# A change to a kernel

A Trainium2 kernel in Tile for eight cores. Each change is traced through the code before it is run; then its result is given, and at the end why.

## The inputs

From the reference program:

~~~python
D_MODEL = 1024
BATCH = 1
SEQ = 1024
DEPTH = 1
ATTN_W = D_MODEL // 2
N_ATTN_HEADS = 8
HEAD_DIM = ATTN_W // N_ATTN_HEADS
POOL_W = D_MODEL - ATTN_W
POOL_WINDOWS = (2, 4, 8, 16)
POOL_C = POOL_W // len(POOL_WINDOWS)
IN_COLS = 3 * ATTN_W + N_ATTN_HEADS + POOL_W
D_FF = 2816
CONV_W = 3
Q_BLOCK = 128
EPS = 1e-6
kernel_name = "hybrid_fox_pool_convffn_adaln"
_drawn_inputs = setup_float32
def setup_float32(seed: int = 0) -> dict:
    key = jax.random.key(0)
    ks = jax.random.split(key, 18)
    f32 = jnp.float32
    nrm = lambda k, shape, s: jax.random.normal(k, shape, f32) * s
    return {
        "x": nrm(ks[0], (BATCH, SEQ, D_MODEL), 1.0),
        "c": nrm(ks[1], (BATCH, D_MODEL), 1.0),
        "mod_w": nrm(ks[2], (DEPTH, D_MODEL, 6 * D_MODEL), 0.5 * D_MODEL ** -0.5),
        "mod_b": nrm(ks[3], (DEPTH, 6 * D_MODEL), 0.02),
        "norm1_g": 1.0 + nrm(ks[4], (DEPTH, D_MODEL), 0.02),
        "norm2_g": 1.0 + nrm(ks[5], (DEPTH, D_MODEL), 0.02),
        "w_in": nrm(ks[6], (DEPTH, D_MODEL, IN_COLS), D_MODEL ** -0.5),
        "b_f": jax.random.uniform(ks[7], (DEPTH, N_ATTN_HEADS), f32, 1.0, 6.0),
        "pool_w": nrm(ks[8], (DEPTH, len(POOL_WINDOWS), POOL_C, POOL_C), POOL_C ** -0.5),
        "pool_scale": 1.0 + nrm(ks[9], (DEPTH, POOL_W), 0.1),
        "w_out": nrm(ks[10], (DEPTH, ATTN_W + POOL_W, D_MODEL), (ATTN_W + POOL_W) ** -0.5),
        "ffn_up": nrm(ks[11], (DEPTH, D_MODEL, 2 * D_FF), D_MODEL ** -0.5),
        "ffn_conv_w": nrm(ks[12], (DEPTH, CONV_W, 2 * D_FF), CONV_W ** -0.5),
        "ffn_conv_b": nrm(ks[13], (DEPTH, 2 * D_FF), 0.02),
        "ffn_down": nrm(ks[14], (DEPTH, D_FF, D_MODEL), D_FF ** -0.5),
        "final_g": 1.0 + nrm(ks[15], (D_MODEL,), 0.02),
    }
def setup_float32(seed=0):
    import zlib
    import numpy as np
    out = dict(_drawn_inputs(seed))
    spreads = {}
    factors = {'norm1_g': 8.0, 'norm2_g': 8.0, 'pool_scale': 3.004, 'ffn_conv_b': 8.0, 'final_g': 2.855}
    for name, (base, spread) in spreads.items():
        noise = np.random.default_rng([zlib.crc32(name.encode()), seed]).standard_normal(out[name].shape)
        drawn = base * np.exp(spread * noise) if base else spread * noise
        out[name] = __import__('jax').numpy.asarray(drawn.astype(out[name].dtype))
    for name, factor in factors.items():
        out[name] = (out[name] * factor).astype(out[name].dtype)
    return out
def setup_inputs():
    return {k: jnp.asarray(v).astype(jnp.bfloat16) for k, v in setup_float32(0).items()}
~~~

## The kernel

This version passes the check below.

~~~python
import numpy as np
import ml_dtypes
from concourse import mybir
import concourse.bass as bass
from concourse.replica_groups import get_cc_xor_peer_info
BF = mybir.dt.bfloat16
F32 = mybir.dt.float32
A = mybir.AluOpType
AF = mybir.ActivationFunctionType
AX = mybir.AxisListType
G8 = [list(range(8))]
ALL = ("core_a", "core_b", "hbm")
NEG = -1.0e30
EPS = 1e-6
FT = ((0, 128), (128, 128), (256, 96))
def input_shard_spec():
    return {
        "w_out": (None, None, "core_a"),
        "ffn_down": (None, None, "core_a"),
        "final_g": ("core_a",),
    }
def _tables():
    k = np.arange(128)
    eye = np.eye(128, dtype=np.float32)
    sb = np.zeros((128, 384), np.float32)
    sb[:, 0:128] = eye
    sb[:, 128:256] = np.where(k[None, :] > k[:, None], NEG, 0.0)
    sb[:, 256:384] = np.where(k[:, None] > k[None, :], NEG, 0.0)
    sf = np.zeros((128, 384), np.float32)
    sf[:, 0:128] = eye
    sf[:, 128:256] = (k[:, None] <= k[None, :])
    sf[:, 256:384] = 1.0
    pb = np.zeros((8, 128, 272), np.float32)
    pf = np.zeros((8, 128, 10), np.float32)
    for r in range(8):
        w = (2, 4, 8, 16)[r // 2]
        d = k[None, :] - k[:, None]
        inside = (d >= 0) & (d < w)
        pb[r, :, 0:128] = inside / float(w) - eye
        pb[r, :, 128:256] = inside / np.minimum(k + 1, w)[None, :] - eye
        d2 = (k[None, :16] + 128) - k[:, None]
        pb[r, :, 256:272] = (d2 < w) / float(w)
        pf[r, :, 0] = 1.0 - r // 4
        pf[r, :, 1] = r // 4
        pf[r, :, 2 + r % 4] = 1.0
        pf[r, :, 6 + r % 4] = 1.0
    return sb.astype(ml_dtypes.bfloat16), sf, pb.astype(ml_dtypes.bfloat16), pf
def kernel(tc, ins, outs):
    nc = tc.nc
    ET = mybir.EngineType
    with tc.manual_schedule(engines={ET.PE, ET.Activation, ET.DVE, ET.SP, ET.Pool}):
        _body(tc, ins, outs)
def _body(tc, ins, outs):
    nc = tc.nc
    out = outs[0][0]
    n_sb, n_sf, n_pb, n_pf = _tables()
    t_sb = nc.inline_tensor(n_sb)
    t_sf = nc.inline_tensor(n_sf)
    t_pb = nc.inline_tensor(n_pb)
    t_pf = nc.inline_tensor(n_pf)
    SYNC = mybir.DependencyInfo(mybir.DependencyClass.Sync, mybir.DependencyReason.DATA)
    def after(later, earlier):
        tc.add_manual_dep(later.ins, earlier.ins.name, SYNC, reason="load order")
    x = ins["x"][0]
    mod_w = ins["mod_w"][0].rearrange("(k p) f -> p k f", p=128)
    w_in = ins["w_in"][0].rearrange("(k p) f -> p k f", p=128)
    w_out = ins["w_out"][0]
    up = ins["ffn_up"][0].rearrange("(k p) f -> p k f", p=128)
    dma = nc.sync.dma_start
    V, S, P, TE = nc.vector, nc.scalar, nc.gpsimd, nc.tensor
    from contextlib import ExitStack
    with ExitStack() as st:
        sb = st.enter_context(tc.sbuf_pool(name="sb", bufs=1))
        wk = st.enter_context(tc.sbuf_pool(name="wk", bufs=2))
        ps = st.enter_context(tc.psum_pool(name="ps", bufs=1))
        def mm_bank(shape=(128, 512), dtype=F32):
            return ps.tile(list(shape), dtype, name="mm", tag="mm", bufs=8)
        def T(name, shape, dtype=BF, tag=None):
            return sb.tile(list(shape), dtype, name=name, tag=tag or name)
        xn = T("xn", [128, 8, 1024], tag="b16a")
        xv = x.rearrange("(t p) f -> p t f", p=128)
        vec = T("vec", [29, 128])
        mbv = T("mbv", [2, 128])
        cst = T("cst", [128, 384])
        S.dma_start(out=vec[0:8, :], in_=ins["c"][:, :].rearrange("a (k p) -> (a k) p", p=128))
        S.dma_start(out=xn[:, 0, :], in_=xv[:, 0, :])
        S.dma_start(out=vec[8:16, :], in_=ins["norm1_g"][0:1, :].rearrange("a (k p) -> (a k) p", p=128))
        S.preload_act_table_set("natural_log_exp_and_others")
        dma(out=cst[:], in_=t_sb[:, :])
        pid = nc.sync.partition_id()
        mw1 = T("mw1", [128, 8, 256], tag="s4")
        for a in range(2):
            dma(out=mw1[:, 4 * a:4 * a + 4, :], in_=mod_w[:, 4 * a:4 * a + 4, bass.ds(pid * 256, 256)])
        mb = ins["mod_b"][0:1, :]
        dma(out=mbv[:], in_=mb[:, bass.ds(pid * 256, 256)].rearrange("a (k p) -> (a k) p", p=128))
        wvf = T("wvf", [128, 8, 65])
        wvs = T("wvs", [128, 8, 65])
        wus = T("wus", [128, 8, 64])
        wqk = T("wqk", [128, 8, 128])
        bf_b = T("bf_b", [128, 1])
        pwt = T("pwt", [128, 64])
        wug = T("wug", [128, 8, 128], tag="s2a")
        cfs = T("cfs", [128, 384], F32)
        dma(out=xn[:, 1, :], in_=xv[:, 1, :])
        dma(out=wvf[:, :, 0:64], in_=w_in[:, :, bass.ds(pid * 64 + 1024, 64)])
        dma(out=wvf[:, :, 64:65], in_=w_in[:, :, bass.ds(pid + 1536, 1)])
        dma(out=xn[:, 2, :], in_=xv[:, 2, :])
        gate0 = dma(out=xn[:, 3, :], in_=xv[:, 3, :])
        dma(out=bf_b[:], in_=ins["b_f"][0:1, bass.ds(pid, 1)].to_broadcast([128, 1]))
        dma(out=wqk[:, :, 0:64], in_=w_in[:, :, bass.ds(pid * 64, 64)])
        dma(out=wqk[:, :, 64:128], in_=w_in[:, :, bass.ds(pid * 64 + 512, 64)])
        dma(out=cfs[:], in_=t_sf[:, :])
        dma(out=wug[:], in_=w_in[:, :, bass.ds((pid // 2) * 128 + 1544, 128)])
        for t in range(4, 6):
            dma(out=xn[:, t, :], in_=xv[:, t, :])
        dma(out=pwt[:], in_=ins["pool_w"][0][bass.ds(pid // 2, 1), :, bass.ds((pid % 2) * 64, 64)].rearrange("a c d -> (a c) d"))
        for t in range(6, 8):
            dma(out=xn[:, t, :], in_=xv[:, t, :])
        dma(out=vec[24:28, :], in_=mb[:, bass.ds(pid * 512 + 2048, 512)].rearrange("a (k p) -> (a k) p", p=128))
        dma(out=vec[16:24, :], in_=ins["norm2_g"][0:1, :].rearrange("a (k p) -> (a k) p", p=128))
        for a in range(2):
            dma(out=vec[28:29, 64 * a:64 * a + 64], in_=ins["pool_scale"][0:1, bass.ds(pid * 64, 64)])
        cpb = T("cpb", [128, 272])
        dma(out=cpb[:], in_=t_pb[bass.ds(pid, 1), :, :].rearrange("a p f -> (a p) f"))
        cpf = T("cpf", [128, 10], F32)
        dma(out=cpf[:], in_=t_pf[bass.ds(pid, 1), :, :].rearrange("a p f -> (a p) f"))
        mw2 = T("mw2", [128, 8, 512], tag="b8")
        for a in range(2):
            dma(out=mw2[:, 4 * a:4 * a + 4, :], in_=mod_w[:, 4 * a:4 * a + 4, bass.ds(pid * 512 + 2048, 512)])
        wc = T("wc", [128, 8, 512])
        for a in range(2):
            dma(out=wc[64 * a:64 * a + 64, :, :], in_=w_out[512 * a:512 * a + 512, :].rearrange("(r p) f -> p r f", p=64))
        xo = T("xo", [128, 2, 512])
        rbp = pid % 4
        chp = pid // 4
        for h in range(2):
            dma(out=xo[:, h, :], in_=x[bass.ds(rbp * 128 + h * 512, 128), bass.ds(chp * 512, 512)])
        cwn = T("cwn", [8, 352])
        for gv in range(2):
            dma(out=cwn[3 * gv:3 * gv + 3, :], in_=ins["ffn_conv_w"][0][:, bass.ds(pid * 352 + gv * 2816, 352)])
            dma(out=cwn[6 + gv:7 + gv, :], in_=ins["ffn_conv_b"][0:1, bass.ds(pid * 352 + gv * 2816, 352)])
        wup = T("wup", [128, 8, 704])
        for a in range(4):
            for gv in range(2):
                gate2 = dma(out=wup[:, 2 * a:2 * a + 2, gv * 352:(gv + 1) * 352],
                    in_=up[:, 2 * a:2 * a + 2, bass.ds(pid * 352 + gv * 2816, 352)])
                if a == 1 and gv == 0:
                    wup_gate = gate2
        fgb = T("fgb", [128, 512])
        gate1 = dma(out=fgb[:], in_=ins["final_g"][:].unsqueeze(0).to_broadcast([128, 512]))
        wd = T("wd", [128, 3, 8, 512])
        dv = ins["ffn_down"][0].rearrange("(r c) f -> c r f", c=352)
        for i, (o, m) in enumerate(FT):
            for a in range(4):
                dma(out=wd[0:m, i, 2 * a:2 * a + 2, :], in_=dv[o:o + m, 2 * a:2 * a + 2, :])
        ident, maskS, maskT = cst[:, 0:128], cst[:, 128:256], cst[:, 256:384]
        identf, tri, onesf = cfs[:, 0:128], cfs[:, 128:256], cfs[:, 256:384]
        bandm, band0, bandh = cpb[:, 0:128], cpb[:, 128:256], cpb[:, 256:272]
        sel0, sel1, pmask = cpf[:, 0:1], cpf[:, 1:2], cpf[:, 2:10]
        mixg = [T(f"mixg{h}", [128, 8, 128]) for h in range(2)]
        m2g = T("m2g", [128, 8, 4], F32)
        x1g = [[T(f"x1g{h}{e}", [128, 8, 256]) for e in range(2)] for h in range(2)]
        sqg = [T(f"sqg{h}", [128, 8], F32) for h in range(2)]
        fg = [[T(f"fg{h}{i}", [128, 8, 128]) for i in range(3)] for h in range(2)]
        m1g = T("m1g", [128, 8, 2], F32)
        ygt = T("yg", [128, 2, 8, 258], F32, tag="yg")
        yg = [ygt[:, h] for h in range(2)]
        dsts = [ygt, m1g, m2g, *mixg, *x1g[0], *x1g[1], *sqg, *fg[0], *fg[1]]
        block = tc.collective(replica_groups=G8, shared_outs=[d[:] for d in dsts], sems=16)
        zz = T("zz", [128, 512])
        V.memset(zz[:], 0.0)
        cc = block.__enter__()
        s_m1, s_m2, s_mix0, s_mix1, s_x0, s_x1, s_q0, s_q1, s_y0, s_y1, *s_f = cc.sems
        late = {}
        ones_b = T("ones_b", [128, 1])
        V.memset(ones_b[:], 1.0)
        nhalf = T("nhalf", [128, 4], F32)
        P.memset(nhalf[:], -0.5)
        epst = T("epst", [128, 1], F32)
        P.memset(epst[:], EPS)
        qa = T("qa", [67, 1024])
        ka = T("ka", [67, 1024])
        va = T("va", [128, 8, 130])
        ONE2 = 1.0 + 16256.0 / 8388608.0
        def fills():
            P.memset(qa[64:67, :].bitcast(F32), ONE2)
            P.memset(va[:, :, 64:65], 1.0)
            P.memset(yg[0], 0.0)
            P.memset(yg[1], 0.0)
        def gather(dst, src, sem, pattern="R p f -> S p R f"):
            inc = cc.remote_dma_broadcast_einops(dst, src, remote_sem=sem, repeat=pattern)
            cc.wait_inc(sem, inc, acquire=[dst])
        def a2a(dst, src, sem):
            inc = cc.remote_dma_broadcast_einops(dst, src, remote_sem=sem, rearrange="R p S f -> S p R f")
            cc.wait_inc(sem, inc, acquire=[dst])
        def mean_eps(dst, ssq):
            V.tensor_scalar(out=dst, in0=ssq, scalar1=1.0 / 1024.0, scalar2=EPS, op0=A.mult, op1=A.add)
        def warm(n):
            for _ in range(n):
                wp = mm_bank()
                TE.matmul(wp[:], zz[:, 0:128], zz[:], start=True, stop=True)
        warm(5)
        ctp = mm_bank([128, 8], BF)
        TE.transpose(ctp[:], vec[0:8, :], ident[0:8, 0:8])
        cs = T("cs", [128, 8], F32)
        V.tensor_copy(out=cs[:], in_=ctp[:])
        ce = T("ce", [128, 8], F32)
        S.activation(out=ce[:], in_=cs[:], func=AF.Exp, scale=-1.0)
        V.tensor_scalar(out=ce[:], in0=ce[:], scalar1=1.0, scalar2=None, op0=A.add)
        V.reciprocal(out=ce[:], in_=ce[:])
        V.tensor_tensor(out=cs[:], in0=cs[:], in1=ce[:], op=A.mult)
        cact = T("cact", [128, 8, 2])
        V.tensor_copy(out=cact[:, :, 0], in_=cs[:])
        V.tensor_tensor(out=cact[:, :, 1], in0=cs[:], in1=cact[:, :, 0], op=A.subtract)
        def matvec(name, w, n, bias):
            p = mm_bank([128, n, 2])
            for i in range(n):
                for k in range(8):
                    TE.matmul(p[:, i, :], w[:, k, i * 128:(i + 1) * 128], cact[:, k, :], start=(k == 0), stop=(k == 7))
            m = T(name, [128, n], F32)
            first = V.tensor_tensor(out=m[:], in0=p[:, :, 0], in1=bias, op=A.add)
            if name == "m1":
                after(gate0, first)
            return m, V.tensor_tensor(out=m[:], in0=m[:], in1=p[:, :, 1], op=A.add)
        def keep(p, n):
            for _ in range(n):
                TE.matmul(p, zz[:, 0:128], zz[:, 0:p.shape[-1]], start=True, stop=True)
        vecT = T("vecT", [128, 29], F32)
        xT = T("xT", [128, 8, 1024], tag="b16b")
        ssx = T("ssx", [128, 8], F32)
        rsx = T("rsx", [128, 8], F32)
        rhl = T("rhl", [128, 8, 2])
        rsb = T("rsb", [128, 1024], F32)
        def x_tmm(t):
            tp = mm_bank([128, 1024], BF)
            for k in range(8):
                TE.transpose(tp[:, k * 128:(k + 1) * 128], xn[:, t, k * 128:(k + 1) * 128], ident)
            return tp
        def x_tev(t, tp):
            dst = xT[:, :, t * 128:(t + 1) * 128]
            src = tp[:].rearrange("p (k f) -> p k f", k=8)
            if t % 2:
                V.tensor_copy(out=dst, in_=src)
            else:
                S.copy(out=dst, in_=src)
        def x_transpose(t):
            x_tev(t, x_tmm(t))
        def x_gram(t):
            x_gram_b(t, x_gram_a(t))
        def x_gram_a(t):
            gp = mm_bank([128, 128])
            for k in range(8):
                v = xT[:, k, t * 128:(t + 1) * 128]
                TE.matmul(gp[:], v, v, start=(k == 0), stop=(k == 7))
            return gp
        def x_gram_b(t, gp):
            junk = wk.tile([128, 128], BF, name="junk", bufs=2)
            V.scalar_tensor_tensor(out=junk[:], in0=gp[:], scalar=1.0, in1=ident, op0=A.mult, op1=A.mult, accum_out=ssx[:, t:t + 1])
        def x_rstd(h):
            b = slice(4 * h, 4 * h + 4)
            mean_eps(rsx[:, b], ssx[:, b])
            S.activation(out=rsx[:, b], in_=rsx[:, b], func=AF.Ln)
            S.activation(out=rsx[:, b], in_=rsx[:, b], func=AF.Exp, scale=-0.5)
        def x_rstd_b(h):
            b = slice(4 * h, 4 * h + 4)
            V.tensor_copy(out=rhl[:, b, 0], in_=rsx[:, b])
            V.tensor_tensor(out=rhl[:, b, 1], in0=rsx[:, b], in1=rhl[:, b, 0], op=A.subtract)
        def x_rbc(h):
            rp = mm_bank()
            for j in range(4):
                for c in range(2):
                    TE.matmul(rp[:, j * 128:(j + 1) * 128], rhl[:, 4 * h + j, c:c + 1].to_broadcast([128, 128]), ident, start=(c == 0), stop=(c == 1))
            return rp
        def x_rbc_ev(h, rp):
            S.copy(out=rsb[:, h * 512:(h + 1) * 512], in_=rp[:])
        wuT = T("wuT", [128, 8, 128], tag="s2b")
        def pool_weights():
            tp = mm_bank([128, 1024], BF)
            for k in range(8):
                TE.transpose(tp[:, k * 128:(k + 1) * 128], wug[:, k, :], ident)
            return tp
        def pool_weights_a(tp):
            S.copy(out=wuT[:].rearrange("p k f -> p (k f)"), in_=tp[:])
        bu1 = T("bu1", [128, 2])
        bu = T("bu", [128, 64], F32)
        def pool_weights_b():
            bp = mm_bank([128, 1])
            for k in range(8):
                TE.matmul(bp[:], wuT_w(k), sh1[:, k:k + 1], start=(k == 0), stop=(k == 7))
            up_ = mm_bank([128, 8, 64])
            for k in range(8):
                TE.matmul(up_[:, k, :], wuT[:, k, :], pwt[:], start=True, stop=True)
            return bp, up_
        def pool_weights_ev(bp, up_):
            V.tensor_copy(out=bu1[:, 0:1], in_=bp[:])
            V.tensor_tensor(out=bu1[:, 1:2], in0=bp[:], in1=bu1[:, 0:1], op=A.subtract)
            V.tensor_tensor(out=wus[:], in0=up_[:], in1=a1[:].unsqueeze(2).to_broadcast([128, 8, 64]), op=A.mult)
        def pool_bias():
            bq = mm_bank([128, 64])
            for c in range(2):
                TE.matmul(bq[:], bu1[:, c:c + 1].to_broadcast([128, 128]), pwt[:], start=(c == 0), stop=(c == 1))
            V.tensor_copy(out=bu[:], in_=bq[:])
        def wuT_w(k):
            return wug[:, k, :]
        a1 = T("a1", [128, 8], F32)
        sh1 = T("sh1", [128, 8])
        bqk = T("bqk", [128, 1], F32)
        bq8 = T("bq8", [64, 1], F32)
        bvf = T("bvf", [128, 65], F32)
        def bias_qk():
            bqp = mm_bank([128, 1])
            for k in range(8):
                TE.matmul(bqp[:], wqk[:, k, :], sh1[:, k:k + 1], start=(k == 0), stop=(k == 7))
            V.tensor_copy(out=bqk[:], in_=bqp[:])
        def scale_qk():
            for k in range(8):
                if k in (1, 4):
                    S.mul(out=wqk[:, k, :], in_=wqk[:, k, :], mul=a1[:, k:k + 1])
                else:
                    (P if k % 2 else V).tensor_scalar(out=wqk[:, k, :], in0=wqk[:, k, :], scalar1=a1[:, k:k + 1], scalar2=None, op0=A.mult)
            V.tensor_scalar(out=bq8[:], in0=bqk[0:64, :], scalar1=0.125, scalar2=None, op0=A.mult)
        def scale_vf():
            V.tensor_tensor(out=wvs[:], in0=wvf[:], in1=a1[:].unsqueeze(2).to_broadcast([128, 8, 65]), op=A.mult)
        def bias_vf():
            bvp = mm_bank([128, 65])
            for k in range(8):
                TE.matmul(bvp[:], sh1[:, k:k + 1].to_broadcast([128, 128]), wvf[:, k, :], start=(k == 0), stop=(k == 7))
            V.tensor_copy(out=bvf[:], in_=bvp[:])
            V.tensor_tensor(out=bvf[:, 64:65], in0=bvf[:, 64:65], in1=bf_b[:], op=A.add)
        zf = T("zf", [128, 8], F32)
        lf = T("lf", [128, 9], F32)
        pre = T("pre", [128, 8], F32)
        P.memset(lf[:, 0:1], 0.0)
        fs = T("fs", [128, 8, 3])
        def qk_mm(h):
            tok = slice(h * 512, (h + 1) * 512)
            qp = mm_bank()
            for k in range(8):
                TE.matmul(qp[:], wqk[:, k, :], xT[:, k, tok], start=(k == 0), stop=(k == 7))
                if k == 3:
                    forget_b(h)
            forget_c(h)
            return qp
        def qk_evac(h, qp):
            tok = slice(h * 512, (h + 1) * 512)
            qt = wk.tile([128, 512], F32, name="qt", bufs=1)
            V.tensor_tensor(out=qt[:], in0=qp[:], in1=rsb[:, tok], op=A.mult)
            S.activation(out=qa[0:64, tok], in_=qt[0:64, :], func=AF.Identity, bias=bq8[:], scale=0.125)
            V.tensor_scalar(out=ka[0:64, tok], in0=qt[64:128, :], scalar1=bqk[64:128, :], scalar2=None, op0=A.add)
        def project(t, p, w):
            for k in range(8):
                TE.matmul(p[:, t % 4, :], xT[:, k, t * 128:(t + 1) * 128], w[:, k, :], start=(k == 0), stop=(k == 7))
        def scaled(h, p, name, n):
            z = wk.tile([128, 4, n], F32, name=name, tag="act", bufs=3)
            V.tensor_tensor(out=z[:], in0=p[:, :, 0:n], in1=rsx[:, 4 * h:4 * h + 4].unsqueeze(2).to_broadcast([128, 4, n]), op=A.mult)
            return z
        def zf_evac(h, p):
            b = slice(4 * h, 4 * h + 4)
            V.tensor_tensor(out=zf[:, b], in0=p[:, :, 64], in1=rsx[:, b], op=A.mult)
            V.tensor_tensor(out=zf[:, b], in0=zf[:, b], in1=bvf[:, 64:65].to_broadcast([128, 4]), op=A.add)
        def v_evac(h, p):
            b = slice(4 * h, 4 * h + 4)
            z = scaled(h, p, "zv", 64)
            P.tensor_tensor(out=va[:, b, 0:64], in0=z[:], in1=bvf[:, 0:64].unsqueeze(1).to_broadcast([128, 4, 64]), op=A.add)
        def u_mm(h, fill=0):
            p = mm_bank([128, 4, 64])
            keep(p[:].rearrange("p a b -> p (a b)"), fill)
            for t in range(4 * h, 4 * h + 4):
                project(t, p, wus)
            return p
        def u_evac(h, p):
            b = slice(4 * h, 4 * h + 4)
            z = scaled(h, p, "zu", 64)
            P.tensor_tensor(out=va[:, b, 65:129], in0=z[:], in1=bu[:].unsqueeze(1).to_broadcast([128, 4, 64]), op=A.add)
        def forget_a(h):
            b = slice(4 * h, 4 * h + 4)
            mn = wk.tile([128, 4], F32, name="mn")
            na = wk.tile([128, 4], F32, name="na")
            V.scalar_tensor_tensor(out=na[:], in0=zf[:, b], scalar=-1.0, in1=zf[:, b], op0=A.mult, op1=A.max)
            V.tensor_scalar(out=mn[:], in0=zf[:, b], scalar1=0.0, scalar2=None, op0=A.min)
            S.activation(out=na[:], in_=na[:], func=AF.Exp, scale=-1.0)
            S.activation(out=na[:], in_=na[:], func=AF.Ln, bias=1.0)
            return mn, na
        def forget_d(h, mn, na):
            V.tensor_tensor(out=lf[:, 4 * h + 1:4 * h + 5], in0=mn[:], in1=na[:], op=A.subtract)
            n = 4 * h + 4
            V.tensor_tensor_scan(out=pre[:, 0:n], data0=onesf[:, 0:n], data1=lf[:, 0:n], initial=0.0, op0=A.mult, op1=A.add)
        def forget_b(h):
            b = slice(4 * h, 4 * h + 4)
            fp = mm_bank([128, 4])
            TE.matmul(fp[:], tri, lf[:, 4 * h + 1:4 * h + 5], start=True, stop=False)
            TE.matmul(fp[:], onesf, pre[:, b], start=False, stop=True)
            nf = wk.tile([128, 4], F32, name="nf")
            V.tensor_scalar(out=fs[:, b, 0], in0=fp[:], scalar1=-1.0, scalar2=None, op0=A.mult)
            V.scalar_tensor_tensor(out=nf[:], in0=fp[:], scalar=-1.0, in1=fs[:, b, 0], op0=A.mult, op1=A.subtract)
            V.tensor_copy(out=fs[:, b, 1], in_=nf[:])
            V.tensor_tensor(out=fs[:, b, 2], in0=nf[:], in1=fs[:, b, 1], op=A.subtract)
        def forget_c(h):
            tp = mm_bank()
            for j in range(4):
                TE.matmul(tp[64:67, j * 128:(j + 1) * 128], fs[:, 4 * h + j, :], ident, start=True, stop=True)
            S.copy(out=ka[64:67, h * 512:(h + 1) * 512], in_=tp[64:67, :])
        mix = [T(f"mix{h}", [128, 2, 512]) for h in range(2)]
        mneg = T("mneg", [128, 8], F32)
        def pool_part(h):
            pp = mm_bank()
            for j in range(4):
                t = 4 * h + j
                TE.matmul(pp[64:128, j * 128:(j + 1) * 128], va[:, t, 65:129], band0 if t == 0 else bandm, start=True, stop=(t == 0))
                if t > 0:
                    TE.matmul(pp[64:128, j * 128:j * 128 + 16], va[:, t - 1, 65:129], bandh, start=False, stop=True)
            S.activation(out=mix[h][64:128, 0, :], in_=pp[64:128, :], func=AF.Identity, bias=0.0, scale=vecT[64:128, 28:29])
            P.tensor_copy(out=mix[h][64:128, 1, :], in_=mix[h][64:128, 0, :])
        sns = {}
        def s_rows(i, fill=0):
            n = (i + 1) * 128
            sns[i] = []
            mm = mneg[:, i:i + 1]
            if n > 512:
                part = wk.tile([128, 2], F32, name="part", bufs=4)
            for c, c0 in enumerate(range(0, n, 512)):
                c1 = min(n, c0 + 512)
                sn = mm_bank()
                if c == 0:
                    keep(sn[:], fill)
                TE.matmul(sn[:, 0:c1 - c0], qa[:, i * 128:(i + 1) * 128], ka[:, c0:c1], start=True, stop=c1 != n)
                if c1 == n:
                    TE.matmul(sn[:, i * 128 - c0:n - c0], ident, maskS, start=False, stop=True)
                V.tensor_reduce(out=mm if n <= 512 else part[:, c:c + 1], in_=sn[:, 0:c1 - c0], axis=AX.X, op=A.max, negate=True)
                sns[i].append((c0, c1, sn))
            if n > 512:
                V.tensor_tensor(out=mm, in0=part[:, 0:1], in1=part[:, 1:2], op=A.min)
        prs = {}
        at_done = []
        def s_exp(i):
            pr = prs[i] = wk.tile([128, 1024], BF, name="pr", tag="act", bufs=3)
            for c0, c1, sn in sns[i]:
                S.activation(out=pr[:, c0:c1], in_=sn[:, 0:c1 - c0], func=AF.Exp, bias=mneg[:, i:i + 1])
        def p_mm(i):
            tp = mm_bank([128, 8, 128], BF)
            for j in range(i + 1):
                TE.transpose(tp[:, j, :], prs[i][:, j * 128:(j + 1) * 128], ident)
            return tp
        def p_ev(i, tp, eng):
            h = i // 4
            if h not in late:
                late[h] = T(f"pT{h}", [128, 4, 4 * h + 4, 128], tag=("pT0", "b8")[h])
            pT = late[h][:, i % 4, 0:i + 1, :]
            prs[i] = pT
            if eng is V:
                V.tensor_copy(out=pT, in_=tp[:, 0:i + 1, :])
            else:
                S.copy(out=pT, in_=tp[:, 0:i + 1, :])
        def pv_mm(i, pv):
            for j in range(i + 1):
                TE.matmul(pv[:, i % 4, :], prs[i][:, j, :], va[:, j, 0:65], start=(j == 0), stop=(j == i))
        def pv_out(pv):
            rc = wk.tile([128, 4, 1], F32, name="rc")
            V.reciprocal(out=rc[:], in_=pv[:, :, 64:65])
            at = wk.tile([128, 4, 64], BF, name="at")
            at_done.append(V.tensor_tensor(out=at[:], in0=pv[:, :, 0:64], in1=rc[:].to_broadcast([128, 4, 64]), op=A.mult))
            return at
        def attn_mix(h, at):
            tps = [mm_bank([64, 512], BF) for _ in range(2)]
            for tp2 in tps:
                for qi in range(4):
                    TE.transpose(tp2[:, qi * 128:(qi + 1) * 128], at[:, qi, :], ident)
            S.copy(out=mix[h][0:64, 1, :], in_=tps[0][:])
            if h == 0:
                after(wup_gate, at_done[0])
            V.tensor_copy(out=mix[h][0:64, 0, :], in_=tps[1][:])
            a2a(mixg[h][:], mix[h][:].rearrange("p c (r f) -> p (c r) f", r=4), (s_mix0, s_mix1)[h])
        m2v = m2g[:].rearrange("p r i -> p (r i)")
        g1 = T("g1", [128, 4], F32)
        g2 = T("g2", [128, 4], F32)
        g2hl = T("g2hl", [128, 4, 2])
        a2o = T("a2o", [128, 4], F32)
        a2 = T("a2", [128, 8], F32)
        sh2 = T("sh2", [128, 8])
        def mod2():
            lo = wk.tile([128, 4], F32, name="lo")
            l2 = wk.tile([128, 4], F32, name="l2")
            V.tensor_scalar(out=lo[:], in0=m2v[:, 0:4], scalar1=sel0, scalar2=None, op0=A.mult)
            V.scalar_tensor_tensor(out=a2[:], in0=m2v[:, 16:24], scalar=1.0, in1=vecT[:, 16:24], op0=A.add, op1=A.mult)
            V.scalar_tensor_tensor(out=g1[:], in0=m2v[:, 4:8], scalar=sel1, in1=lo[:], op0=A.mult, op1=A.add)
            V.tensor_scalar(out=l2[:], in0=a2[:, 0:4], scalar1=sel0, scalar2=None, op0=A.mult)
            V.tensor_copy(out=sh2[:], in_=m2v[:, 8:16])
            V.scalar_tensor_tensor(out=a2o[:], in0=a2[:, 4:8], scalar=sel1, in1=l2[:], op0=A.mult, op1=A.add)
            l3 = wk.tile([128, 4], F32, name="l3")
            P.tensor_scalar(out=l3[:], in0=m2v[:, 24:28], scalar1=sel0, scalar2=None, op0=A.mult)
            P.tensor_scalar(out=g2[:], in0=m2v[:, 28:32], scalar1=sel1, scalar2=None, op0=A.mult)
            P.tensor_tensor(out=g2[:], in0=g2[:], in1=l3[:], op=A.add)
            P.tensor_copy(out=g2hl[:, :, 0], in_=g2[:])
            P.tensor_tensor(out=g2hl[:, :, 1], in0=g2[:], in1=g2hl[:, :, 0], op=A.subtract)
        def mod2_g2b():
            gp = mm_bank()
            g2b = late["g2b"] = T("g2b", [128, 512], F32, tag="s2a")
            for ct in range(4):
                for c in range(2):
                    TE.matmul(gp[:, ct * 128:(ct + 1) * 128], g2hl[:, ct, c:c + 1].to_broadcast([128, 128]), ident, start=(c == 0), stop=(c == 1))
            S.copy(out=g2b[:], in_=gp[:])
        def x_own():
            xoT = late["xoT"] = T("xoT", [128, 2, 4, 128], tag="s2b")
            for h in range(2):
                tp = mm_bank([128, 4, 128], BF)
                for ct in range(4):
                    TE.transpose(tp[:, ct, :], xo[:, h, ct * 128:(ct + 1) * 128], ident)
                S.copy(out=xoT[:, h, :, :], in_=tp[:])
        x1n = T("x1n", [128, 2, 512], F32, tag="s4")
        x1fs = [None, None]
        def mix_out(h):
            x1f = x1fs[h] = wk.tile([128, 4, 128], F32, name="x1f", bufs=2)
            x1b = wk.tile([128, 4, 128], BF, name="x1b", bufs=2)
            sq = wk.tile([128, 4, 128], BF, name="sq", bufs=2)
            sqs_[h] = sq
            sem = (s_x0, s_x1)[h]
            ops = []
            for ct in range(4):
                op = mm_bank([128, 128])
                for r in range(8):
                    TE.matmul(op[:], wc[:, r, ct * 128:(ct + 1) * 128], mixg[h][:, r, :], start=(r == 0), stop=(r == 7))
                ops.append(op)
            def evac(e):
                two = (2 * e, 2 * e + 1)
                for ct in two:
                    V.scalar_tensor_tensor(out=x1f[:, ct, :], in0=ops[ct][:], scalar=g1[:, ct:ct + 1], in1=late["xoT"][:, h, ct, :], op0=A.mult, op1=A.add)
                for ct in two:
                    V.tensor_scalar(out=x1b[:, ct, :], in0=x1f[:, ct, :], scalar1=a2o[:, ct:ct + 1], scalar2=None, op0=A.mult)
                S.activation(out=sq[:, two[0]:two[1] + 1, :], in_=x1f[:, two[0]:two[1] + 1, :], func=AF.Square)
                inc = cc.remote_dma_broadcast_einops(x1g[h][e][:], x1b[:, 2 * e:2 * e + 2, :].rearrange("p c f -> p (c f)"), remote_sem=sem, repeat="R p f -> S p R f")
                if e:
                    cc.wait_inc(sem, 2 * inc, acquire=[t[:] for t in x1g[h]])
            return evac
        sqs_ = [None, None]
        def mix_sq(h):
            sq = sqs_[h]
            sqp = mm_bank([128, 1])
            for ct in range(4):
                TE.matmul(sqp[:], sq[:, ct, :], ones_b[:], start=(ct == 0), stop=(ct == 3))
            sqs = wk.tile([128, 1], F32, name="sqs")
            V.tensor_copy(out=sqs[:], in_=sqp[:])
            gather(sqg[h][:].unsqueeze(2), sqs[:], (s_q0, s_q1)[h])
        def x1_nat(h):
            tp = mm_bank()
            for ct in range(4):
                TE.transpose(tp[:, ct * 128:(ct + 1) * 128], x1fs[h][:, ct, :], identf)
            S.copy(out=x1n[:, h, :], in_=tp[:])
        def ktile(h, k):
            return x1g[h][k % 4 // 2][:].rearrange("p (c r) (t f) -> p c t r f", c=2, t=2)[:, k // 4, k % 2]
        rbs = [None, None]
        def norm2_a(h):
            s4 = wk.tile([128, 4], F32, name="s4")
            V.tensor_tensor(out=s4[:], in0=sqg[h][:, 0:4], in1=sqg[h][:, 4:8], op=A.add)
            mean_eps(s4[:], s4[:])
            rb16 = rbs[h] = wk.tile([128, 4], BF, name="rb16")
            if h == 0:
                S.activation(out=s4[:], in_=s4[:], func=AF.Ln)
                S.activation(out=rb16[:], in_=s4[:], func=AF.Exp, scale=-0.5)
            else:
                P.tensor_tensor(out=rb16[:], in0=s4[:], in1=nhalf[:], op=A.pow)
        def norm2_b(h):
            rb16 = rbs[h]
            rp = mm_bank()
            for b in range(4):
                TE.matmul(rp[:, b * 128:(b + 1) * 128], rb16[:, b:b + 1].to_broadcast([128, 128]), ident, start=True, stop=True)
            rs = wk.tile([128, 512], BF, name="rs")
            S.copy(out=rs[:], in_=rp[:])
            for k in range(8):
                src = ktile(h, k)
                (P if k >= (4, 6)[h] else V).tensor_tensor(out=src, in0=src, in1=rs[:].rearrange("p (r f) -> p r f", r=4), op=A.mult)
        cwf = T("cwf", [128, 3, 8], F32)
        nb = T("nb", [128, 3, 2], F32)
        cbb = T("cbb", [128, 3, 2], F32)
        def ffn_consts(fill=0):
            cp = mm_bank([128, 3, 8], BF)
            bp = mm_bank([128, 3, 2])
            for i, (o, m) in enumerate(FT):
                TE.transpose(cp[0:m, i, :], cwn[:, o:o + m], ident[0:8, 0:8])
            for i, (o, m) in enumerate(FT):
                for gv in range(2):
                    for k in range(8):
                        TE.matmul(bp[0:m, i, gv:gv + 1], wup[:, k, gv * 352 + o:gv * 352 + o + m], sh2[:, k:k + 1], start=(k == 0), stop=(k == 7))
            return cp, bp
        bps = T("bps", [128, 3, 2], F32)
        def ffn_consts_b(cp, bp):
            at_ = late["a"] = T("a", [128, 3, 2, 1026], tag="b16b")
            for sl, m in ((slice(0, 2), 128), (slice(2, 3), 96)):
                V.tensor_copy(out=cwf[0:m, sl, :], in_=cp[0:m, sl, :])
            for sl, m in ((slice(0, 2), 128), (slice(2, 3), 96)):
                V.tensor_copy(out=bps[0:m, sl, :], in_=bp[0:m, sl, :])
            for sl, m in ((slice(0, 2), 128), (slice(2, 3), 96)):
                n = sl.stop - sl.start
                w = cwf[0:m, sl, :]
                P.tensor_scalar(out=nb[0:m, sl, :], in0=bps[0:m, sl, :], scalar1=-1.0, scalar2=None, op0=A.mult)
                P.tensor_tensor(out=cbb[0:m, sl, :], in0=w[:, :, 0:6:3], in1=w[:, :, 1:6:3], op=A.add)
                P.tensor_tensor(out=cbb[0:m, sl, :], in0=cbb[0:m, sl, :], in1=w[:, :, 2:6:3], op=A.add)
                P.tensor_tensor(out=cbb[0:m, sl, :], in0=cbb[0:m, sl, :], in1=bps[0:m, sl, :], op=A.mult)
                P.tensor_tensor(out=cbb[0:m, sl, :], in0=cbb[0:m, sl, :], in1=w[:, :, 6:8], op=A.add)
                P.tensor_copy(out=at_[0:m, sl, :, 0:2], in_=nb[0:m, sl, :].unsqueeze(3).to_broadcast([m, n, 2, 2]))
        cvs = {}
        def up_mm(h, i, gv, fill=0):
            o, m = FT[i]
            p = mm_bank()
            keep(p[:], fill)
            for k in range(8):
                TE.matmul(p[0:m, :], wup[:, k, gv * 352 + o:gv * 352 + o + m], ktile(h, k), start=(k == 0), stop=(k == 7))
            return p
        def up_part(h, gs, tiles, ks):
            for (i, gv), p in zip(gs, tiles):
                o, m = FT[i]
                for k in ks:
                    TE.matmul(p[0:m, :], wup[:, k, gv * 352 + o:gv * 352 + o + m], ktile(h, k), start=(k == 0), stop=(k == 7))
        def up_conv(h, i, gv, p):
            o, m = FT[i]
            a = late["a"][:, i, gv, :]
            s = 2 + h * 512
            S.copy(out=a[0:m, s:s + 512], in_=p[0:m, :])
            t0 = wk.tile([128, 512], BF, name="t0")
            S.activation(out=t0[0:m, :], in_=p[0:m, :], func=AF.Identity, bias=cbb[0:m, i, gv:gv + 1], scale=cwf[0:m, i, 3 * gv + 2:3 * gv + 3])
            t1 = wk.tile([128, 512], BF, name="t1")
            V.scalar_tensor_tensor(out=t1[0:m, :], in0=a[0:m, s - 1:s + 511], scalar=cwf[0:m, i, 3 * gv + 1:3 * gv + 2], in1=t0[0:m, :], op0=A.mult, op1=A.add)
            t2 = wk.tile([128, 512], BF, name=f"t2{gv}")
            V.scalar_tensor_tensor(out=t2[0:m, :], in0=a[0:m, s - 2:s + 510], scalar=cwf[0:m, i, 3 * gv:3 * gv + 1], in1=t1[0:m, :], op0=A.mult, op1=A.add)
            cvs[gv] = t2
        def up_act(h, i):
            o, m = FT[i]
            th = wk.tile([128, 512], BF, name="th")
            S.activation(out=th[0:m, :], in_=cvs[0][0:m, :], func=AF.Silu)
            at = wk.tile([128, 2, 512], BF, name="act", tag="act", bufs=3)
            V.tensor_tensor(out=at[0:m, 0, :], in0=th[0:m, :], in1=cvs[1][0:m, :], op=A.mult)
            P.tensor_copy(out=at[0:m, 1, :], in_=at[0:m, 0, :])
            a2a(fg[h][i][0:m], at[0:m].rearrange("p c (r f) -> p (c r) f", r=4), s_f[3 * h + i])
        def ffn_up(h, i):
            for gv in range(2):
                up_conv(h, i, gv, up_mm(h, i, gv))
            up_act(h, i)
        CUT = ((0, 320), (320, 192))
        yos = [None, None]
        def down_part(h, e, p, tiles):
            c0, n_ = CUT[e]
            for i in tiles:
                m = FT[i][1]
                for r in range(8):
                    TE.matmul(p[:, 0:n_], fg[h][i][0:m, r, :], wd[0:m, i, r, c0:c0 + n_], start=(i == 0 and r == 0), stop=(i == 2 and r == 7))
        def down_ev(h, e, p):
            c0, n_ = CUT[e]
            c = slice(c0, c0 + n_)
            if e == 0:
                yos[h] = wk.tile([128, 258], F32, name="yo", bufs=2)
                late["x2"] = wk.tile([128, 512], F32, name="x2", bufs=1)
            yo, x2 = yos[h], late["x2"]
            V.tensor_tensor(out=x2[:, c], in0=p[:, 0:n_], in1=late["g2b"][:, c], op=A.mult)
            V.tensor_tensor(out=x2[:, c], in0=x2[:, c], in1=x1n[:, h, c], op=A.add)
            junk = wk.tile([128, 384], BF, name="junk2", bufs=1)
            S.activation(out=junk[:, 0:n_], in_=x2[:, c], func=AF.Square, accum_out=yo[:, 256 + e:257 + e])
            V.tensor_tensor(out=yo[:, c0 // 2:(c0 + n_) // 2].bitcast(BF), in0=x2[:, c], in1=fgb[:, c], op=A.mult)
            if e:
                to_root(h, yo)
        def to_root(h, yo):
            arrivals = {}
            for arm in tc.SwitchCoreId([mybir.EngineType.Pool], n=512):
                rank = arm.logical % 8
                root = arm.logical - rank
                if root not in arrivals:
                    arrivals[root] = sum(get_cc_xor_peer_info(root + r, r, node_id_4=arm.node_id_4).peer_dma_mask.bit_count() for r in range(8))
                to = get_cc_xor_peer_info(arm.logical, rank, node_id_4=arm.node_id_4)
                cc.remote_dma(yg[h][:, rank, :], yo[:], remote_sem=(s_y0, s_y1)[h], pid=to.peer_pid, routing_id=to.peer_routing_id, dma_engine_mask=to.peer_dma_mask)
                if rank == 0:
                    cc.wait_inc((s_y0, s_y1)[h], arrivals[root], acquire=[yg[h]])
        def final(h):
            rs = wk.tile([128, 4], F32, name="rsf")
            V.tensor_reduce(out=rs[:], in_=yg[h][:, :, 256:258].rearrange("p (c r) e -> p r c e", c=2), axis=AX.XY, op=A.add)
            S.activation(out=rs[:], in_=rs[:], func=AF.Ln, scale=1.0 / 1024.0, bias=epst[:])
            S.activation(out=rs[:], in_=rs[:], func=AF.Exp, scale=-0.5)
            for n, r in enumerate((0, 4, 1, 5, 2, 6, 3, 7)):
                y = yg[h][:, r, 0:256].bitcast(BF)
                o = late["o"][:, h, r % 4, r // 4, :]
                if r in (2, 6):
                    S.mul(out=o, in_=y, mul=rs[:, r % 4:r % 4 + 1])
                else:
                    V.tensor_scalar(out=o, in0=y, scalar1=rs[:, r % 4:r % 4 + 1], scalar2=None, op0=A.mult)
                t = h * 512 + (r % 4) * 128
                if n < 2:
                    dma(out=out[t:t + 128, (r // 4) * 512:(r // 4) * 512 + 512], in_=o)
                elif n % 2:
                    dma(out=out[t:t + 128, :], in_=late["o"][:, h, r % 4, :, :].rearrange("p c f -> p (c f)"))
        warm(6)
        btp = mm_bank([128, 2], BF)
        TE.transpose(btp[:], mbv[:], ident[0:2, 0:2])
        mbT = T("mbT", [128, 2], F32)
        V.tensor_copy(out=mbT[:], in_=btp[:])
        m1, m1w = matvec("m1", mw1, 2, mbT[:])
        gather(m1g[:], m1[:], s_m1)
        fills()
        x_transpose(0)
        vtp = mm_bank([128, 16], BF)
        TE.transpose(vtp[:], vec[0:16, :], ident[0:16, 0:16])
        V.tensor_copy(out=vecT[:, 0:16], in_=vtp[:])
        x_transpose(1)
        x_gram(0)
        warm(2)
        x_transpose(2)
        gp1 = x_gram_a(1)
        m1v = m1g[:].rearrange("p r i -> p (r i)")
        V.scalar_tensor_tensor(out=a1[:], in0=m1v[:, 8:16], scalar=1.0, in1=vecT[:, 8:16], op0=A.add, op1=A.mult)
        V.tensor_copy(out=sh1[:], in_=m1v[:, 0:8])
        scale_vf()
        vp0 = mm_bank([128, 4, 65])
        project(0, vp0, wvs)
        project(1, vp0, wvs)
        x_gram_b(1, gp1)
        tp3 = x_tmm(3)
        x_tev(3, tp3)
        project(2, vp0, wvs)
        gp2 = x_gram_a(2)
        bias_vf()
        x_gram_b(2, gp2)
        bias_qk()
        gp3 = x_gram_a(3)
        scale_qk()
        x_gram_b(3, gp3)
        x_rstd(0)
        project(3, vp0, wvs)
        pw0 = pool_weights()
        x_rstd_b(0)
        zf_evac(0, vp0)
        rp = x_rbc(0)
        mn, na = forget_a(0)
        x_rbc_ev(0, rp)
        v_evac(0, vp0)
        forget_d(0, mn, na)
        pool_weights_a(pw0)
        qp = qk_mm(0)
        tp4 = x_tmm(4)
        pw = pool_weights_b()
        qk_evac(0, qp)
        x_tev(4, tp4)
        tp5 = x_tmm(5)
        TE.transpose((vtp := mm_bank([128, 29], BF))[:], vec[:, :], ident[0:29, 0:29])
        pool_weights_ev(*pw)
        for i in range(4):
            s_rows(i)
            s_exp(i)
        V.tensor_copy(out=vecT[:, 16:29], in_=vtp[:, 16:29])
        up0 = u_mm(0)
        pool_bias()
        u_evac(0, up0)
        pt = [p_mm(0), p_mm(1)]
        p_ev(0, pt[0], V)
        p_ev(1, pt[1], V)
        m2, m2w = matvec("m2", mw2, 4, vecT[:, 24:28])
        gather(m2g[:], m2[:], s_m2)
        pt = p_mm(2)
        p_ev(2, pt, S)
        pt = p_mm(3)
        p_ev(3, pt, V)
        tp6 = x_tmm(6)
        pv = mm_bank([128, 4, 65])
        for i in range(4):
            pv_mm(i, pv)
        x_tev(6, tp6)
        pool_part(0)
        at0 = pv_out(pv)
        gp4 = x_gram_a(4)
        attn_mix(0, at0)
        x_tev(5, tp5)
        tp7 = x_tmm(7)
        S.copy(out=xT[:, :, 896:1024], in_=tp7[:].rearrange("p (k f) -> p k f", k=8))
        x_gram_b(4, gp4)
        gp6 = x_gram_a(6)
        gp5 = x_gram_a(5)
        x_gram_b(6, gp6)
        x_gram_b(5, gp5)
        mod2()
        vp1 = mm_bank([128, 4, 65])
        for t in range(4, 7):
            project(t, vp1, wvs)
        x_own()
        x_gram(7)
        project(7, vp1, wvs)
        x_rstd(1)
        x_rstd_b(1)
        zf_evac(1, vp1)
        mn, na = forget_a(1)
        ev = mix_out(0)
        ev(0)
        rp = x_rbc(1)
        x_rbc_ev(1, rp)
        forget_d(1, mn, na)
        ev(1)
        v_evac(1, vp1)
        qp = qk_mm(1)
        mix_sq(0)
        wd_gate = cc.last_trigger
        after(gate1, wd_gate)
        up1 = u_mm(1, 2)
        qk_evac(1, qp)
        u_evac(1, up1)
        s_rows(4)
        s_exp(4)
        norm2_a(0)
        s_rows(5)
        s_rows(6)
        cp, bp = ffn_consts()
        norm2_b(0)
        s_exp(5)
        p0, p1 = mm_bank(), mm_bank()
        gs = ((0, 0), (0, 1))
        s_rows(7)
        ffn_consts_b(cp, bp)
        up_part(0, gs, (p0, p1), range(4))
        p_ev(4, p_mm(4), S)
        s_exp(6)
        p_ev(5, p_mm(5), S)
        up_part(0, gs, (p0, p1), range(4, 8))
        s_exp(7)
        p_ev(6, p_mm(6), V)
        S.preload_act_table_set("silu_and_others")
        pv = mm_bank([128, 4, 65])
        pv_mm(4, pv)
        pv_mm(5, pv)
        pv_mm(6, pv)
        p_ev(7, p_mm(7), V)
        p2 = mm_bank()
        up_part(0, ((1, 0),), (p2,), range(4))
        pool_part(1)
        pv_mm(7, pv)
        up_part(0, ((1, 0),), (p2,), range(4, 8))
        at1 = pv_out(pv)
        attn_mix(1, at1)
        p3 = up_mm(0, 1, 1)
        up_conv(0, 0, 0, p0)
        x1_nat(0)
        ev = mix_out(1)
        ev(0)
        ev(1)
        p4 = mm_bank()
        up_part(0, ((2, 0),), (p4,), range(6))
        mix_sq(1)
        up_part(0, ((2, 0),), (p4,), range(6, 8))
        up_conv(0, 0, 1, p1)
        up_act(0, 0)
        up_conv(0, 1, 0, p2)
        p5 = up_mm(0, 2, 1)
        mod2_g2b()
        x1_nat(1)
        norm2_a(1)
        up_conv(0, 1, 1, p3)
        norm2_b(1)
        up_act(0, 1)
        up_conv(0, 2, 0, p4)
        up_conv(0, 2, 1, p5)
        up_act(0, 2)
        ffn_up(1, 0)
        ffn_up(1, 1)
        ffn_up(1, 2)
        S.preload_act_table_set("natural_log_exp_and_others")
        late["o"] = T("o", [128, 2, 4, 2, 512], tag="b16a")
        for h in range(2):
            for e in range(2):
                d = mm_bank()
                down_part(h, e, d, (0, 1, 2))
                down_ev(h, e, d)
        final(0)
        final(1)
        block.__exit__(None, None, None)
~~~

## The check

Each version is built for the chip and then run in the instruction-level simulator with its race detector on. The run must end, and the outputs must be finite and agree with the reference within bounds. A version can fail by a data race, a semaphore race, a deadlock, NaN or inf, wrong values, a read of memory that it has not written, or a refusal by the build. The simulator fills memory that was never written with NaN and refuses most reads of bytes that still belong to an earlier tile. Tile gives a tile its slot at its first write; tiles of one tag take their slots in the order in which the code first writes them, while other ready work may be reordered; a deadlock over slots is found when the kernel is built.

## Change 1, to the kernel above

~~~diff
--- before.py
+++ after.py
@@ -550,24 +550,26 @@
         rbs = [None, None]
         def norm2_a(h):
             s4 = wk.tile([128, 4], F32, name="s4")
-            V.tensor_tensor(out=s4[:], in0=sqg[h][:, 0:4], in1=sqg[h][:, 4:8], op=A.add)
-            mean_eps(s4[:], s4[:])
+            P.tensor_tensor(out=s4[:], in0=sqg[h][:, 0:4], in1=sqg[h][:, 4:8], op=A.add)
+            P.tensor_scalar(out=s4[:], in0=s4[:], scalar1=1.0 / 1024.0, scalar2=EPS, op0=A.mult, op1=A.add)
             rb16 = rbs[h] = wk.tile([128, 4], BF, name="rb16")
             if h == 0:
                 S.activation(out=s4[:], in_=s4[:], func=AF.Ln)
                 S.activation(out=rb16[:], in_=s4[:], func=AF.Exp, scale=-0.5)
             else:
                 P.tensor_tensor(out=rb16[:], in0=s4[:], in1=nhalf[:], op=A.pow)
-        def norm2_b(h):
+        def norm2_b(h, fill=0):
             rb16 = rbs[h]
             rp = mm_bank()
+            keep(rp[:], fill)
             for b in range(4):
                 TE.matmul(rp[:, b * 128:(b + 1) * 128], rb16[:, b:b + 1].to_broadcast([128, 128]), ident, start=True, stop=True)
-            rs = wk.tile([128, 512], BF, name="rs")
+            rs = rbs[h] = wk.tile([128, 512], BF, name="rs")
             S.copy(out=rs[:], in_=rp[:])
-            for k in range(8):
+        def norm2_mul(h, eng, ks):
+            for k in ks:
                 src = ktile(h, k)
-                (P if k >= (4, 6)[h] else V).tensor_tensor(out=src, in0=src, in1=rs[:].rearrange("p (r f) -> p r f", r=4), op=A.mult)
+                eng.tensor_tensor(out=src, in0=src, in1=rbs[h][:].rearrange("p (r f) -> p r f", r=4), op=A.mult)
         cwf = T("cwf", [128, 3, 8], F32)
         nb = T("nb", [128, 3, 2], F32)
         cbb = T("cbb", [128, 3, 2], F32)
@@ -583,11 +585,12 @@
             return cp, bp
         bps = T("bps", [128, 3, 2], F32)
         def ffn_consts_b(cp, bp):
-            at_ = late["a"] = T("a", [128, 3, 2, 1026], tag="b16b")
             for sl, m in ((slice(0, 2), 128), (slice(2, 3), 96)):
                 V.tensor_copy(out=cwf[0:m, sl, :], in_=cp[0:m, sl, :])
             for sl, m in ((slice(0, 2), 128), (slice(2, 3), 96)):
                 V.tensor_copy(out=bps[0:m, sl, :], in_=bp[0:m, sl, :])
+        def ffn_consts_c():
+            at_ = late["a"] = T("a", [128, 3, 2, 1026], tag="b16b")
             for sl, m in ((slice(0, 2), 128), (slice(2, 3), 96)):
                 n = sl.stop - sl.start
                 w = cwf[0:m, sl, :]
@@ -793,41 +796,51 @@
         mix_sq(0)
         wd_gate = cc.last_trigger
         after(gate1, wd_gate)
-        up1 = u_mm(1, 2)
+        cp, bp = ffn_consts()
         qk_evac(1, qp)
-        u_evac(1, up1)
-        s_rows(4)
-        s_exp(4)
-        norm2_a(0)
+        ffn_consts_b(cp, bp)
+        s_rows(4, 3)
         s_rows(5)
         s_rows(6)
-        cp, bp = ffn_consts()
+        norm2_a(0)
         norm2_b(0)
+        norm2_mul(0, P, range(3))
+        up1 = u_mm(1)
+        s_exp(4)
+        s_rows(7)
+        ffn_consts_c()
+        t4 = p_mm(4)
         s_exp(5)
         p0, p1 = mm_bank(), mm_bank()
         gs = ((0, 0), (0, 1))
-        s_rows(7)
-        ffn_consts_b(cp, bp)
-        up_part(0, gs, (p0, p1), range(4))
-        p_ev(4, p_mm(4), S)
+        up_part(0, gs, (p0, p1), range(2))
         s_exp(6)
-        p_ev(5, p_mm(5), S)
-        up_part(0, gs, (p0, p1), range(4, 8))
+        u_evac(1, up1)
+        norm2_mul(0, P, (3,))
+        p_ev(4, t4, V)
+        t5 = p_mm(5)
+        p_ev(5, t5, V)
         s_exp(7)
-        p_ev(6, p_mm(6), V)
+        norm2_mul(0, V, range(4, 8))
         S.preload_act_table_set("silu_and_others")
+        t6 = p_mm(6)
+        up_part(0, gs, (p0, p1), range(2, 4))
+        p_ev(6, t6, V)
         pv = mm_bank([128, 4, 65])
         pv_mm(4, pv)
         pv_mm(5, pv)
+        t7 = p_mm(7)
+        p_ev(7, t7, V)
+        pool_part(1)
+        up_part(0, gs, (p0, p1), range(4, 7))
         pv_mm(6, pv)
-        p_ev(7, p_mm(7), V)
+        pv_mm(7, pv)
+        at1 = pv_out(pv)
+        up_part(0, gs, (p0, p1), range(7, 8))
         p2 = mm_bank()
-        up_part(0, ((1, 0),), (p2,), range(4))
-        pool_part(1)
-        pv_mm(7, pv)
-        up_part(0, ((1, 0),), (p2,), range(4, 8))
-        at1 = pv_out(pv)
+        up_part(0, ((1, 0),), (p2,), range(2))
         attn_mix(1, at1)
+        up_part(0, ((1, 0),), (p2,), range(2, 8))
         p3 = up_mm(0, 1, 1)
         up_conv(0, 0, 0, p0)
         x1_nat(0)
@@ -845,8 +858,10 @@
         mod2_g2b()
         x1_nat(1)
         norm2_a(1)
+        norm2_b(1, 6)
+        norm2_mul(1, P, (6, 7))
+        norm2_mul(1, V, range(6))
         up_conv(0, 1, 1, p3)
-        norm2_b(1)
         up_act(0, 1)
         up_conv(0, 2, 0, p4)
         up_conv(0, 2, 1, p5)
~~~

### Trace

1. The hunks in order.
 - `norm2_a`: the sum and the mean/eps step move from V to P, on `sqg[h]` and `s4` (SBUF, [128,4] fp32).
 - `norm2_b`: takes `fill`, stores `rs` in `rbs[h]`, and loses its multiply loop, which becomes `norm2_mul(h, eng, ks)` on the `x1g` tiles.
 - `ffn_consts_b` is split. The tile `a` (tag `b16b`, shared with `xT`) and the P arithmetic become `ffn_consts_c`.
 - First-half block: `ffn_consts` moves up, `u_mm(1)`/`u_evac(1)` move down, `s_rows(7)` and `p_mm(4)` are issued earlier, all four `p_ev` run on V, and `up_part` is cut finer. This touches tag `mm` (8 banks), tag `act` (3 slots), `part` (4) and `va`.
 - Second half: `norm2_b(1, 6)` and its multiplies go before `up_conv(0, 1, 1, p3)`.

2. Pool operands in `norm2_a`. `sqg[h]` and `s4` are SBUF fp32, so the Trainium skill's ban on GpSimd touching PSUM is not met. The chain `s4 = sum`, then in-place mult/add, stays on equal partitions, so no core reads partitions written by another, which is the case the Trainium skill's GPSIMD page warns of; Tile also tracks the dependency. `sqg[h]` is acquired by the wait in `gather`, which `mix_sq(h)` issues before `norm2_a(h)` in both halves. For h=0 the `Ln`/`Exp` pair still precedes the `silu_and_others` preload. This closes.

3. Does `rbs[h]` carry the right tile? `norm2_a` sets it to `rb16`. `norm2_b` takes `rb16 = rbs[h]` first, uses it in four matmuls, then sets `rbs[h]` to `rs`. Every `norm2_mul(h, ...)` call follows `norm2_b(h)`. `rs` has 2 slots (wk default) and two tiles are made, so `rs` of h=0 lives safely until V's multiplies. The `keep` fills are whole matmuls with start and stop into `rp`, and the later four start=True matmuls overwrite all 512 columns.

4. Is each `ktile` multiplied exactly once, and before its read? For h=0: P does 0..2, then 3, and V does 4..7, eight in all. Reads: `up_part(..., range(2))` follows P's 0..2; `range(2, 4)` follows P's 3; `range(4, 7)` and `range(7, 8)` follow V's 4..7. `p2` takes `range(2)` then `range(2, 8)`, after all of them. For h=1: P 6, 7 and V 0..5, with the readers in `ffn_up(1, ...)` later. start falls at k=0 and stop at k=7, once per tile. p0, p1 and p2 are separate banks, so no `first_mm` in another tile clears their bits. No gap remains.

5. Tag `b16b`: could `a` be first written while `xT` still has readers? The last `xT` reader is now `u_mm(1)` through `project(t, p, wus)`. `ffn_consts_c()` comes two calls after `s_exp(4)`, hence after `u_mm(1)` in code. Its first write is `P.tensor_copy(out=at_[...0:2])`, which waits for PE to finish `u_mm(1)`. `xT` is first written far earlier, in `x_transpose(0)`, so the order is xT, then a. `late["a"]` is first used in `up_conv(0, 0, 0, p0)`, later. `u_mm(1)` itself waits for nothing behind `ffn_consts_c` on P: it needs `wus`, `xT` and a bank. Closed.

6. `ffn_consts` moved up. It reads `sh2` (written in `mod2()`, before), `cwn`, and `wup`. The `wup` loads on SP wait through `after(wup_gate, at_done[0])` for V's first `pv_out`, long past. `gate1`, which waits for the trigger in `mix_sq(0)`, sits on SP behind the `wup` loads, so it cannot hold them. `ffn_consts_b` fills `cwf` and `bps` on V before `ffn_consts_c` reads them.

7. PSUM banks, counted as tiles live in program order.
 - After `qk_mm(1)` and `mix_sq(0)`: qp. `ffn_consts` makes 3. `qk_evac` and `ffn_consts_b` free all three.
 - `s_rows(4, 3)` takes 2 (columns 0-512, 512-640); `s_rows(5)` 2 more and `s_rows(6)` 2 more: 6. `norm2_b` makes 7, and the S copy drops it to 6. `up1`: 7. `s_exp(4)`: 5. `s_rows(7)`: 7. `t4`: 8.
 - `s_exp(5)`: 6. First writes of p0 and p1: 8. `s_exp(6)`: 6. `u_evac`: 5. `p_ev(4)`: 4. t5 makes 5, then 4. `s_exp(7)`: 2.
 - t6 gives 3; with pv, after `p_ev(6)`, 3; t7 4; the pool bank 4; later p2 and two `tps` give 5.
 The peak is exactly 8, twice. Does either ninth demand appear? `t4` needs `s_exp(4)` done, and p0/p1 need `s_exp(5)` done; both are earlier on S and depend only on earlier `s_rows`. No cycle.

8. Tag `act`, 3 slots, first-write order: zv1, pr4, pr5, pr6, zu1, pr7. After zv1 is consumed, pr4..pr6 fill all three. zu1, written by V in `u_evac(1)`, needs pr4 released by `p_mm(4)`, which PE issues before. pr7 needs zu1 released by P's add, or pr5 by `p_mm(5)`; both precede `s_exp(7)` in code, and `p_mm(5)` needs pr5, a bank (step 7) and the PE work issued before it. Had `t4` stayed below `u_evac(1)`, V would wait on something behind it; it does not. The `part` tag holds tiles for i=4..7, four in four slots.

9. `va` and attention. `pool_part(1)` reads `va[:, 3..7, 65:129]`; `u_evac(1)` writes 4..7 earlier, and `u_evac(0)` wrote 3. `pv_mm(4)`, `pv_mm(5)` follow `p_ev(4)`, `p_ev(5)`; `pv_mm(6)`, `pv_mm(7)` follow `p_ev(6)`, `p_ev(7)`. `prs[i]` is read as `pr` by `p_mm(i)` before `p_ev` replaces it. `pv_out` follows all four. `pT1` takes the `b8` slot from `mw2`, last read by `matvec("m2", ...)`.

10. Second half. `norm2_b(1, 6)` adds `rp` while p3, p4, p5, gp and tp may be live: six banks. P's `norm2_a(1)` waits for `sqg[1]`, which every core sends in `mix_sq(1)`, earlier than its own `norm2_a(1)`, so cores do not wait in a ring. The collective order, `mix_sq(0)`, `attn_mix(1)`, `mix_out(1)`, `mix_sq(1)`, `up_act`, is unchanged, and no semaphore count changes.

11. Weighing: no step leaves a fault. The tightest places are the two 8-bank peaks, closed by `s_exp(4)` and `s_exp(5)`, and the first write of `a` over `xT`, closed by `u_mm(1)` standing before `ffn_consts_c()`. The forecast is that the version passes.

Verdict before the run: it passes the check (chance of passing: 88 in 100).

### Result

The version passed the check.

## Why change 1 passed

A near version deadlocked:

~~~text
concourse.bass_interp.DeadlockException: Deadlock detected!
Tile a_1040 (needed by I-1050, InstTensorCopy from kernel.py::601) is waiting for a slot of tag 'b16b' of pool 'sb' (bufs=1); all of that tag's slots are held by xT_247.
If the tiles on a line above must be live at the same time, raise bufs= for their tag or give some of them another tag.
Core 0, ins I-1051, InstTensorScalarPtr from kernel.py::596 deadlocked waiting for instruction I-1050, InstTensorCopy from kernel.py::601 to start in instruction I-1051
Core 0, ins I-1052, InstTensorTensor from kernel.py::597 deadlocked waiting for instruction I-1051, InstTensorScalarPtr from kernel.py::596 to start in instruction I-1052
[cut]
~~~

From that version to this one:

~~~diff
--- before.py
+++ after.py
@@ -586,9 +586,10 @@
         bps = T("bps", [128, 3, 2], F32)
         def ffn_consts_b(cp, bp):
-            at_ = late["a"] = T("a", [128, 3, 2, 1026], tag="b16b")
             for sl, m in ((slice(0, 2), 128), (slice(2, 3), 96)):
                 V.tensor_copy(out=cwf[0:m, sl, :], in_=cp[0:m, sl, :])
             for sl, m in ((slice(0, 2), 128), (slice(2, 3), 96)):
                 V.tensor_copy(out=bps[0:m, sl, :], in_=bp[0:m, sl, :])
+        def ffn_consts_c():
+            at_ = late["a"] = T("a", [128, 3, 2, 1026], tag="b16b")
             for sl, m in ((slice(0, 2), 128), (slice(2, 3), 96)):
                 n = sl.stop - sl.start
@@ -808,4 +809,5 @@
         s_exp(4)
         s_rows(7)
+        ffn_consts_c()
         t4 = p_mm(4)
         s_exp(5)
~~~

The riskiest place is tile `a`, which shares the single slot of tag `b16b` with `xT`. Its first write is the Pool copy `P.tensor_copy(out=at_[0:m, sl, :, 0:2], ...)`, which must wait for the last reader of `xT`, `u_mm(1)`. Here `ffn_consts_c()` stands after `u_mm(1)`, and the Pool work that the PE needs before `u_mm(1)`, the sum and mean in `norm2_a(0)`, stands before it. Nothing that `u_mm(1)` needs is queued behind the copy.

In the near version that copy was still inside `ffn_consts_b(cp, bp)`, ahead of `norm2_a(0)`. The message says that `a_1040`, needed by I-1050, waits for a `b16b` slot held by `xT_247`, and that later Pool arithmetic waits for I-1050. The printed part stops short of the PE. The likely rest of the cycle is that `norm2_a(0)` now runs on Pool behind I-1050, `norm2_b(0)` needs its `rb16`, and `u_mm(1)` follows `norm2_b(0)` on the PE.

In the kernel before the change, `u_mm(1, 2)` stood ahead of `ffn_consts_b`, and the sum and mean ran on V. The deciding rule, one slot and a first write that waits for the earlier tile's release, comes from the code's `bufs=1` and the message.

On a chip. No chip run of this version is shown, and a pass in the simulator leaves that open.

The trace in hindsight. The forecast was right, and step 5 decided it: `u_mm(1)` precedes `ffn_consts_c()`, so the write of `a` has its slot freed by earlier work. Step 5 is incomplete rather than false: "it needs `wus`, `xT` and a bank" leaves out `norm2_b(0)`, queued before it on the PE and fed by Pool's `norm2_a(0)`; both precede the copy. The bank recount in step 7 holds, with 8 at `t4` and 8 at p0/p1. Step 8's remark that a lower `t4` would make V wait "on something behind it" was not run and shows no cycle by itself, since `p_mm(4)` is PE work. The pass settles the doubts over the `b16b`, `act` and `mm` slots for this version. Two statements are too broad, without changing the forecast. In step 6 only the `wup` loads from `a == 1` on wait behind `wup_gate`; the first two are not held. In step 7 `s_exp(4)` and `s_exp(5)` do not depend only on earlier `s_rows`: on S they also stand behind the `Ln`/`Exp` of `norm2_a(0)` and the copy of `norm2_b(0)`, which need Pool's sum.

To carry over. When work is moved onto an in-order engine, or a tile reusing a one-slot tag is first written there, check that nothing the slot's last reader needs, including what precedes that reader on its own engine, is queued behind that first write.
